# A change to a kernel

A Trainium2 kernel in Tile for eight cores. Each change is traced through the code before it is run; then its result is given, and at the end why.

## The inputs

From the reference program:

~~~python
D_MODEL = 1024
BATCH = 1
SEQ = 1024
DEPTH = 1
RWKV_HEADS = 8
RWKV_HEAD_DIM = 64
RWKV_WIDTH = RWKV_HEADS * RWKV_HEAD_DIM
DECAY_LORA = 64
AAA_LORA = 64
GATE_LORA = 160
RWKV_SIZES = (RWKV_WIDTH, RWKV_WIDTH, RWKV_WIDTH, DECAY_LORA, AAA_LORA, GATE_LORA)
RWKV_COLS = sum(RWKV_SIZES)
RWKV_GN_EPS = 64e-5
LRU_WIDTH = 512
LRU_BLOCKS = 8
LRU_BLOCK_DIM = LRU_WIDTH // LRU_BLOCKS
CONV_WIDTH = 4
LRU_C = 8.0
ATTN_HEAD_DIM = 64
DILATION_PAIRS = ((128, 1), (512, 4), (2048, 16))
N_GROUPS = len(DILATION_PAIRS)
HEADS_PER_GROUP = 4
ATTN_HEADS = N_GROUPS * HEADS_PER_GROUP
ATTN_WIDTH = ATTN_HEADS * ATTN_HEAD_DIM
ATTN_OUT_WIDTH = HEADS_PER_GROUP * ATTN_HEAD_DIM
BLK = 128
N_BUCKETS = 32
MAX_DISTANCE = 2048
NEG_INF = -1e30
N_BRANCHES = 3
D_FF = 4 * D_MODEL
RMS_EPS = 1e-6
IN_SIZES = (RWKV_COLS, LRU_WIDTH, LRU_WIDTH, ATTN_WIDTH, ATTN_WIDTH, ATTN_WIDTH, N_BRANCHES * D_MODEL)
D_IN = sum(IN_SIZES)
kernel_name = 'hybrid_rwkv7_rglru_dilated_attn_block'
~~~

The reference program's inputs, by name, type and shape, before any split over the cores:

~~~text
x: bfloat16 [1, 1024, 1024]
rel_bias: bfloat16 [32, 12]
norm_mix_g: bfloat16 [1, 1024]
w_in: bfloat16 [1, 1024, 8224]
rwkv_mu: bfloat16 [1, 1824]
rwkv_w0: bfloat16 [1, 512]
rwkv_w_up: bfloat16 [1, 64, 512]
rwkv_a0: bfloat16 [1, 512]
rwkv_a_up: bfloat16 [1, 64, 512]
rwkv_g_up: bfloat16 [1, 160, 512]
rwkv_k_k: bfloat16 [1, 512]
rwkv_k_a: bfloat16 [1, 512]
rwkv_r_k: bfloat16 [1, 8, 64]
rwkv_ln_g: bfloat16 [1, 512]
rwkv_ln_b: bfloat16 [1, 512]
proj_a: bfloat16 [1, 512, 1024]
conv_w: bfloat16 [1, 4, 512]
conv_b: bfloat16 [1, 512]
lru_wa: bfloat16 [1, 8, 64, 64]
lru_ba: bfloat16 [1, 512]
lru_wx: bfloat16 [1, 8, 64, 64]
lru_bx: bfloat16 [1, 512]
lru_lambda: bfloat16 [1, 512]
proj_b: bfloat16 [1, 512, 1024]
q_norm_g: bfloat16 [1, 64]
k_norm_g: bfloat16 [1, 64]
proj_c: bfloat16 [1, 256, 1024]
w_out: bfloat16 [1, 1024, 1024]
norm_mlp_g: bfloat16 [1, 1024]
mlp_up: bfloat16 [1, 1024, 4096]
mlp_down: bfloat16 [1, 4096, 1024]
~~~

## The kernel

This version passes the check below. Parts that the changes do not touch are left out, as marked.

~~~python
import math
import ml_dtypes
import numpy as np
import concourse.bass as bass
from concourse import mybir
BF = mybir.dt.bfloat16
F32 = mybir.dt.float32
AF = mybir.ActivationFunctionType
OP = mybir.AluOpType
GROUPS = [list(range(8))]
KAP = math.exp(-0.5)
NP_BF = ml_dtypes.bfloat16
CORES = ("core_a", "core_b", "hbm")
L0, L1 = 1152, 384
LT_ALL = L0 + 2 * L1
def input_shard_spec():
    row = (None, CORES)
    return {
        "rwkv_k_k": row,
        "rwkv_k_a": row,
        "rwkv_r_k": (None, CORES, None),
        "rwkv_ln_g": row,
# ... lines 23 to 31 left out
def _t5(dist):
    d = np.maximum(dist, 0)
    large = 16 + (
        np.log(np.maximum(d, 1).astype(np.float32) / np.float32(16))
        / np.float32(math.log(2048 / 16))
        * np.float32(16)
    ).astype(np.int32)
    large = np.minimum(large, 31)
    return np.where(d < 16, d, large)
# ... lines 41 to 67 left out
def kernel(tc, ins, outs):
    nc = tc.nc
    out = outs[0][0]
    V, S, P, T = nc.vector, nc.scalar, nc.gpsimd, nc.tensor
# ... lines 72 to 91 left out
    def sb(shape, dt, name, tag=None, bufs=None):
        kw = {}
        if tag:
            kw["tag"] = tag
        if bufs:
            kw["bufs"] = bufs
        return pool.tile(shape, dt, name=name, **kw)
    def pg(name, dt=F32, n=512):
        return pp.tile([128, n], dt, name=name, tag="g", bufs=4)
    def pf(name, dt=F32, n=512):
        return pp.tile([128, n], dt, name=name, tag="f", bufs=2)
    def pw_(name, dt=F32, n=512):
        return pp.tile([128, n], dt, name=name, tag="w", bufs=2)
    def mm(o, lhsT, rhs, start=True, stop=True, skip=False):
        return T.matmul(o, lhsT=lhsT, rhs=rhs, start=start, stop=stop, skip_group_check=skip)
    def after(b, a, dep=None):
        tc.add_manual_dep(b.ins, a.ins.name, dep or order_dep, reason="order")
    wslot = lambda name, dt=BF, n=4096: wp.tile([128, n], dt, name=name, tag="w", bufs=10)
# ... lines 110 to 118 left out
    wlru = slot_c[:, 1024:2048].rearrange("p (i k c) -> p i k c", i=2, k=8)
    lora = slot_c[:, 2048:4096].rearrange("p (i c) -> p i c", i=4)
    wup, aup, gup1, gup2 = lora[0:65, 0], lora[0:65, 1], lora[:, 2], lora[0:32, 3]
# ... lines 122 to 140 left out
    prow2b = sb([13, 64], BF, "prow2b")
    wm = sb([128, 512], BF, "wm", tag="sq")
    V.memset(wm[:], 0.0)
    apid = nc.scalar.partition_id()
# ... lines 145 to 163 left out
    def cblk(i):
        return cb[:, i * 128 : (i + 1) * 128]
    ident = cblk(0)
    m_3 = cb[:, 128:512].rearrange("p (a t) -> p a t", a=3)
    m_lvl = {d: cblk(4 + i) for i, d in enumerate((1, 2, 4, 8, 16, 32, 64))}
    bd1, bdm, flip, cent, m_1t = (cblk(i) for i in range(11, 16))
    hT = sb([128, 8, 128], BF, "hT", tag="Reff")
    hp = sb([128, 8], BF, "hp")
    ss = sb([128, 4], F32, "ss")
    scr = sb([128, 1024], BF, "scr", tag="Tb", bufs=3)
    sq_act = S.activation(scr[:, 0:512], xs[:, 0:512], AF.Square, accum_out=ss[:, 0:1])
    for a_, b_ in ((slice(0, 3), mu3), (slice(3, 4), ins["rwkv_k_k"][:, :]), (slice(4, 5), ins["rwkv_k_a"][:, :])):
        after(lda(out=prow2[a_, :], in_=b_), sq_act)
    V.tensor_tensor_reduce(
        out=scr[:, 512:1024], in0=xs[:, 512:1024], in1=xs[:, 512:1024], scale=1.0, scalar=0.0,
        op0=OP.mult, op1=OP.add, accum_out=ss[:, 2:3],
    )
# ... lines 181 to 183 left out
    V.scalar_tensor_tensor(out=ms[:, 0:1], in0=ss[:, 2:3], scalar=1.0 / 1024, in1=ms[:, 0:1], op0=OP.mult, op1=OP.add)
# ... lines 185 to 197 left out
    for q in range(2):
        pt = pg("pt_x")
        for j in range(4):
            for e in range(2):
# ... lines 202 to 205 left out
        if q == 0:
# ... lines 207 to 209 left out
            )
        else:
            for j in range(4):
                ev_act = S.activation(hT[:, 4 + j, :], pt[:, j * 128 : (j + 1) * 128], AF.Copy, scale=par[:, 4 + j : 5 + j])
    epsr = sb([128, 1], F32, "epsr")
    epsg = sb([128, 1], F32, "epsg")
# ... lines 216 to 226 left out
    sp8 = sb([128, 8], F32, "sp8")
    S.activation(sp8[:], par[:, 8:16], AF.Square, accum_out=ss[:, 1:2])
    ps_p = pf("ps_p")
    after(mm(ps_p[:, 0:1], ones_f[:], ss[:, 1:2]), x_mm)
# ... lines 231 to 235 left out
    V.scalar_tensor_tensor(out=hp[:], in0=par[:, 8:16], scalar=rsp[:], in1=par[:, 0:8], op0=OP.mult, op1=OP.mult)
# ... lines 237 to 239 left out
        with tc.collective(replica_groups=GROUPS, stream="gx%d" % q, shared_outs=[ev], sems=1) as cc:
# ... lines 241 to 245 left out
    def cload(out, in_, eng=None):
        d = (eng or nc.sync).dma_start(out=out, in_=in_)
        tc.add_manual_dep(d.ins, chain[-3].ins.name, sync_dep, reason="throttle")
        chain.append(d)
    cload(wr[:, 0], in_=w_in_k[:, :, bass.ds(pid * 64, 64)])
    cload(gup1, in_=ins["rwkv_g_up"][0, 0:128, :])
    cload(gup2, in_=ins["rwkv_g_up"][0, 128:160, :])
    cload(wr[:, 2], in_=w_in_k[:, :, bass.ds(pid * 64 + 1024, 64)])
    def warm(n, src, behind):
        ps = pw_("ps_warm")
        for i in range(n):
            after(mm(ps[:], src[:, 0:128], src[:, 0:512], skip=True), behind)
    one_mu = sb([128, 6], F32, "one_mu")
    V.tensor_scalar(one_mu[:, 3:6], par[:, 16:19], -1.0, 1.0, op0=OP.mult, op1=OP.add)
    g1act = sb([128, 128], BF, "g1act")
    g2act = sb([32, 128], BF, "g2act")
    snd1 = sb([64, 8, 2, 128], BF, "snd1", tag="th")
    sndg = sb([64, 8, 128], BF, "sndg", tag="lf")
    rcv1 = slot_i[0:64, 0:2048].rearrange("p (q r t) -> p q r t", q=2, r=8)
    rcvg = slot_i[0:64, 2048:3072].rearrange("p (r t) -> p r t", r=8)
    tanh_last = [None]
    def lora_in(i, c0, m):
        zl = pg("zl")
        for k in range(8):
            mm(zl[0:m, 1:129], wl[:, k, c0 : c0 + m], hT[:, k, :], start=(k == 0), stop=(k == 7), skip=True)
        for k in range(8):
            mm(zl[0:m, 0:1], wl[:, k, c0 : c0 + m], hp[:, k : k + 1], start=False, stop=(k == 7), skip=True)
        t1 = sb([128, 128], F32, "lt1", tag="lt1", bufs=2)
        S.activation(t1[0:m, :], zl[0:m, 1:129], AF.Copy, scale=one_mu[0:m, 3 + i : 4 + i])
        f = sb([128, 128], F32, "lfx", tag="lfx", bufs=2)
        if i == 0:
            V.scalar_tensor_tensor(
                out=f[0:64], in0=zl[0:64, 0:128], scalar=par[0:64, 16:17], in1=t1[0:64], op0=OP.mult, op1=OP.add
            )
            V.scalar_tensor_tensor(
                out=aact[0:64, :], in0=zl[64:128, 0:128], scalar=par[64:128, 16:17], in1=t1[64:128], op0=OP.mult, op1=OP.add
            )
            S.activation(wact[0:64, :], f[0:64], AF.Tanh)
        else:
            V.scalar_tensor_tensor(
                out=f[0:m], in0=zl[0:m, 0:128], scalar=par[0:m, 16 + i : 17 + i], in1=t1[0:m], op0=OP.mult, op1=OP.add
            )
            tanh_last[0] = S.activation(f[0:m], f[0:m], AF.Tanh, scale=0.5)
            dst = g1act if i == 1 else g2act
            V.tensor_scalar(dst[:], f[0:m], 0.5, 0.5, op0=OP.mult, op1=OP.add)
    def lora_up(qi):
        pu = pg("pu")
        for h2 in range(4):
            o = pu[:, h2 * 128 : (h2 + 1) * 128]
            cs = slice(h2 * 128, (h2 + 1) * 128)
            if qi == 0:
                mm(o, wup[:, cs], wact[:])
            elif qi == 1:
                mm(o, aup[:, cs], aact[:])
            else:
                after(mm(o, gup1[:, cs], g1act[:], stop=False), z_last)
                mm(o, gup2[:, cs], g2act[:], start=False)
        if qi < 2:
            tu = sb([128, 512], F32, "tu", tag="f4", bufs=4)
            tu_act = S.activation(tu[:], pu[:], AF.Tanh, scale=0.5)
            for e in range(2):
                o_ = V.tensor_scalar(
                    snd1[:, e::2, qi, :],
                    tu[64 * e : 64 * e + 64, :].rearrange("p (h t) -> p h t", h=4),
                    0.5, 0.5, op0=OP.mult, op1=OP.add,
                )
            return o_
        for e in range(2):
            a_ = S.activation(
                sndg[:, e::2, :], pu[64 * e : 64 * e + 64, :].rearrange("p (h t) -> p h t", h=4), AF.Copy,
            )
        return a_
    lora_in(0, 0, 128)
    lora_up(0)
    snd1_op = lora_up(1)
    with tc.collective(replica_groups=GROUPS, stream="lo", shared_outs=[rcv1], sems=1) as cc:
        inc = cc.remote_dma_broadcast_einops(
            rcv1, snd1[:], remote_sem=cc.sems[0], rearrange="R p S q f -> S p q R f"
        )
        cc.wait_inc(cc.sems[0], inc, acquire=[rcv1])
    chain[:] = [snd1_op] * 3
    for row, n, src in (
        (0, 1, ins["rwkv_r_k"][0]), (1, 1, ins["rwkv_ln_g"][:, :]), (2, 1, ins["rwkv_ln_b"][:, :]),
        (3, 4, ins["conv_w"][0]), (7, 1, ins["conv_b"][:, :]), (8, 1, ins["lru_ba"][:, :]), (9, 1, ins["lru_bx"][:, :]),
        (10, 1, ins["lru_lambda"][:, :]), (11, 1, ins["q_norm_g"][:, :]), (12, 1, ins["k_norm_g"][:, :]),
    ):
        after(ldp(out=prow2b[row : row + n, :], in_=src), snd1_op)
    cload(cb[:, 128:], in_=c_cb[:, 128:])
    for i in range(2):
        cload(wlru[:, i], in_=w_in_k[:, :, bass.ds(pid * 64 + 1824 + i * 512, 64)])
    for i, (kind, g) in enumerate([(0, 0), (0, 1), (0, 2), (1, 1), (1, 2), (2, 1), (2, 2), (1, 0), (2, 0)]):
        cload(
            watt[:, :, i * 64 : (i + 1) * 64] if i < 7 else watt0[:, :, (i - 7) * 64 : (i - 6) * 64],
            w_in_k[:, :, bass.ds(hg * 64 + (2848 + 768 * kind + 256 * g), 64)],
        )
    cload(ohs, in_=c_oh[bass.ds(pid % 2, 1), :, :].rearrange("o b l -> (o b) l"))
    cload(
        tabl[0:32, :].unsqueeze(2),
        ins["rel_bias"][:, :].rearrange("b (g h) -> b g h", g=3)[:, :, bass.ds(hg, 1)],
    )
    for s in range(2):
        r = slice(64 * s, 64 * s + 64)
        cload(wa_bd[r, r], ins["lru_wa"][0, 0])
        cload(wx_bd[r, r], ins["lru_wx"][0, 0])
    for b in range(3):
        cload(wg[:, b], w_in_k[:, :, bass.ds(pid * 128 + 5152 + 1024 * b, 128)])
    cload(prow3[:], in_=ins["norm_mlp_g"].rearrange("o (k p) -> (o k) p", p=128))
    cload(idf[:], in_=c_id[:, :])
    lora_in(1, 128, 128)
    lora_in(2, 256, 32)
    t2_last = [None]
    def t2_mm(w, name, ps_of=None):
        ps = (ps_of or pg)(name)
        for k in range(8):
            for s in range(2):
                t2_last[0] = mm(
                    ps[64 * s : 64 * s + 64, :],
                    w[:, k, :], every[:, k, 4 * s : 4 * s + 4, :].rearrange("p r t -> p (r t)"), start=(k == 0), stop=(k == 7),
                )
        return ps
    lo, hi = slice(0, 64), slice(64, 128)
    lerp_act = {}
    z_rkv = {i: None for i in range(3)}
    def lerp(i):
        ps = z_rkv[i]
        t1 = sb([128, 512], F32, "t1", tag="f4", bufs=4)
        lerp_act[i] = S.activation(t1[:], ps[:], AF.Copy, scale=one_mu[:, i : i + 1])
        f = sb([128, 512], BF, "rkv%d" % i)
        ops = [
            V.scalar_tensor_tensor(
                out=f[:, 1:512], in0=ps[:, 0:511], scalar=pc(i), in1=t1[:, 1:512], op0=OP.mult, op1=OP.add
            ),
            V.tensor_copy(f[lo, 0:1], t1[lo, 0:1]),
            V.scalar_tensor_tensor(
                out=f[hi, 0:1], in0=ps[lo, 511:512], scalar=pc(i, lo), in1=t1[hi, 0:1], op0=OP.mult, op1=OP.add
            ),
        ]
        if i != 1:
            late(*ops)
        return f
    def late(*ops):
        for o in ops:
            after(o, bt_op)
    ps_p2 = pf("ps_p2")
    for e in range(2):
        mm(ps_p2[64 * e : 64 * e + 64, 0:5], prow2[:], ident[0:5, 0:5])
    pa2 = sb([128, 18], F32, "pa2")
    V.tensor_copy(pa2[:, 0:5], ps_p2[:, 0:5])
    def pc(i, r=slice(0, 128)):
        return pa2[r, i : i + 1]
    V.tensor_scalar(one_mu[:, 0:3], pa2[:, 0:3], -1.0, 1.0, op0=OP.mult, op1=OP.add)
    z_rkv[1] = t2_mm(wr[:, 1], "z_rkv", pg)
    z_rkv[0] = t2_mm(wr[:, 0], "z_rkv", pf)
    z_rkv[2] = t2_mm(wr[:, 2], "z_rkv", pf)
    z_last = t2_last[0]
    snd1_act = lora_up(2)
    with tc.collective(replica_groups=GROUPS, stream="lg", shared_outs=[rcvg], sems=1) as cc:
        inc = cc.remote_dma_broadcast_einops(
            rcvg, sndg[:], remote_sem=cc.sems[0], rearrange="R p S f -> S p R f"
        )
        cc.wait_inc(cc.sems[0], inc, acquire=[rcvg])
    f_k = lerp(1)
    sq = sb([128, 512], BF, "sq", tag="sq")
    S.activation(sq[:], f_k[:], AF.Square, scale=pc(3))
    ps_ss = pg("ps_ss")
    mm(ps_ss[:], bd1, sq[:])
    lag = sb([128, 3, 512], BF, "lag")
    def lag_copy(qi):
        src = rcvg if qi == 2 else rcv1[:, qi]
        for s in range(2):
            o_ = V.tensor_copy(
                lag[64 * s : 64 * s + 64, qi].rearrange("p (r t) -> p r t", r=4), src[:, 4 * s : 4 * s + 4, :]
            )
            if qi == 2:
                late(o_)
    lag_copy(0)
    lam, aa, gg = lag[:, 0, :], lag[:, 1, :], lag[:, 2, :]
    Gc = sb([128, 512], F32, "Gc", tag="f4", bufs=4)
    V.tensor_tensor_scan(
        out=Gc[:], data0=rmask[:].rearrange("p a b -> p (a b)"), data1=lam, initial=0.0, op0=OP.mult, op1=OP.add
    )
    G4 = Gc[:].rearrange("p (q t) -> p q t", q=4)
    X = sb([128, 512], F32, "X", tag="f4", bufs=4)
    V.scalar_tensor_tensor(
        out=X[:].rearrange("p (q t) -> p q t", q=4), in0=G4[:, :, 127:128].to_broadcast([128, 4, 128]),
        scalar=-0.5, in1=G4, op0=OP.mult, op1=OP.add,
    )
    X3 = sb([128, 512], F32, "X3", tag="f4", bufs=4)
    V.tensor_sub(X3[:], X[:], lam)
    e1 = sb([128, 512], BF, "e1", tag="e1")
    e2 = sb([128, 512], BF, "e2", tag="e2")
    e3 = sb([128, 512], BF, "e3", tag="e3")
    set6 = S.preload_act_table_set("natural_log_exp_and_others")
    after(set6, tanh_last[0])
    e_acts = [
        S.activation(e3[:], X3[:], AF.Exp, scale=-KAP),
        S.activation(e2[:], X[:], AF.Exp, scale=KAP),
    ]
    for e in e_acts:
        after(e, set6)
    def wload(src, a, b, name, m=4, t=None):
        t = wslot(name)[:] if t is None else t
        v = t[:, 0 : a * b].rearrange("p (a b) -> p a b", a=a)
        m = min(m, a)
        for i in range(m):
            cload(v[:, i * a // m : (i + 1) * a // m], src[:, i * a // m : (i + 1) * a // m])
        return v
    ssc = sb([128, 512], F32, "ssc", tag="ssc")
    V.tensor_scalar_max(ssc[:], ps_ss[:], 1e-24)
    inv = ssc
    a6 = S.activation(inv[:], ssc[:], AF.Ln, scale=float(2**17))
    kk_act = S.activation(inv[:], inv[:], AF.Exp, scale=-0.5, bias=lnc[:])
    e_acts.append(S.activation(e1[:], X[:], AF.Exp, scale=-KAP))
    after(e_acts[-1], kk_act)
    kkn = sb([128, 512], BF, "kkn", tag="kkn")
    V.scalar_tensor_tensor(out=kkn[:], in0=f_k[:], scalar=pc(3), in1=inv[:], op0=OP.mult, op1=OP.mult)
    AR = sb([128, 4, 2, 128], BF, "AR")
    def q4(t):
        return t.rearrange("p (q t) -> p q t", q=4)
    V.scalar_tensor_tensor(
        out=AR[:, :, 0, :], in0=q4(kkn[:]), scalar=-1.0, in1=q4(e3[:]), op0=OP.mult, op1=OP.mult
    )
    bk = sb([128, 512], BF, "bk", tag="bk")
    lag_copy(1)
    V.tensor_mul(bk[:], kkn[:], aa)
    Bt = sb([128, 512], BF, "Bt")
    bt_op = V.tensor_mul(Bt[:], bk[:], e2[:])
    LT = slot_h[:, 0 : 1024].rearrange("p (a b) -> p a b", a=8)
    Mb = slot_h[:, 1024 : 2048].rearrange("p (a b) -> p a b", a=8)
    MTb = slot_h[:, 2048 : 3072].rearrange("p (a b) -> p a b", a=8)
    idr = ident.unsqueeze(1).to_broadcast([128, 4, 128])
    def c4(t):
        return t.rearrange("p (c t) -> p c t", c=4)
    Tb = sb([128, 8, 128], BF, "Tb", tag="Tb", bufs=3)
    TbT = sb([128, 8, 128], BF, "TbT", tag="Tb", bufs=3)
    for h in range(2):
        hs = slice(64 * h, 64 * h + 64)
        cs = slice(4 * h, 4 * h + 4)
        pl = pg("ps_L")
        for q in range(4):
            mm(pl[:, q * 128 : (q + 1) * 128], AR[hs, q, 0, :], Bt[hs, q * 128 : (q + 1) * 128])
        V.tensor_tensor(out=Tb[:, cs, :], in0=c4(pl[:]), in1=m_lvl[1].unsqueeze(1).to_broadcast([128, 4, 128]), op=OP.mult)
        pl = pg("ps_LT")
        for q in range(4):
            lvl_mm = mm(pl[:, q * 128 : (q + 1) * 128], Bt[hs, q * 128 : (q + 1) * 128], AR[hs, q, 0, :])
        lt_act = S.activation(LT[:, cs, :], c4(pl[:]), AF.Copy)
        V.tensor_tensor(out=TbT[:, cs, :], in0=c4(pl[:]), in1=m_1t.unsqueeze(1).to_broadcast([128, 4, 128]), op=OP.mult)
        V.tensor_tensor(out=Mb[:, cs], in0=Tb[:, cs, :], in1=idr, op=OP.add)
        V.tensor_tensor(out=MTb[:, cs], in0=TbT[:, cs, :], in1=idr, op=OP.add)
    AX = slot_h[:, 3072 : 4096].rearrange("p (a b) -> p a b", a=8)
    Btok = slot_i[:, 3072 : 3584].rearrange("p (a b) -> p a b", a=8)
    Ktok = slot_i[:, 3584 : 4096].rearrange("p (a b) -> p a b", a=8)
    Vtok = slot_j[:, 0 : 512].rearrange("p (a b) -> p a b", a=8)
    def tok_copies():
        for src, dst in ((f_v, Vtok), (None, AX), (Bt, Btok), (Kt, Ktok)):
            pt = pg("pt_tok", BF)
            for q in range(4):
                i_ = AR[:, q, 0, :] if src is None else src[:, q * 128 : (q + 1) * 128]
                T.transpose(pt[:, q * 128 : (q + 1) * 128], i_, ident)
            o = (AX[:, :, 0:64] if dst is AX else dst[:]).rearrange("p (s q) j -> p q s j", s=2)
            S.activation(o, pt[:].rearrange("p (q s j) -> p q s j", q=4, s=2), AF.Copy)
    RT = slot_i[:, 0 : 3072].rearrange("p (a c b) -> p a c b", a=8, c=3)
    def masked_a(c):
        s, q = c // 4, c % 4
        hs = slice(64 * s, 64 * s + 64)
        pa = pg("ps_A")
        mm(pa[:, 0:128], Bt[hs, q * 128 : (q + 1) * 128], AR[hs, q, 1, :])
        mm(pa[:, 128:384], Kt[hs, q * 128 : (q + 1) * 128], AR[hs, q, :, :])
        V.tensor_tensor(
            out=RT[:, c], in0=pa[:, 0:384].rearrange("p (a t) -> p a t", a=3), in1=m_3, op=OP.mult
        )
    def par_cols(t, d, e):
        return t.rearrange("p (n e d) -> p n e d", e=2, d=d)[:, :, e, :]
    def par_cols4(t, d, e):
        return t.rearrange("p c (n e d) -> p c n e d", e=2, d=d)[:, :, :, e, :]
    tbs = {}
    def level_t(d, h):
        nb = 64 // d
        if h == 0:
            tbs[d] = sb([128, 8, 128], BF, "Tb", tag="Tb", bufs=3)
            P.memset(tbs[d][:], 0.0)
        pt = pg("ps_T")
        for c in range(4):
            mm(
# ... lines 530 to 533 left out
        if nb == 1:
# ... lines 535 to 537 left out
            )
        else:
            o = V.tensor_tensor(
                out=par_cols4(tbs[d][:, hs, :], d, 0), in0=pt[:, 0:256].rearrange("p (c n d) -> p c n d", c=4, d=d),
# ... lines 542 to 544 left out
    def level_m(d, h):
        hs = slice(4 * h, 4 * h + 4)
        tb = tbs[d]
        ps = pg("ps_M")
        def cv(a, c):
            return ps[:, a + c * 64 : a + (c + 1) * 64].rearrange("p (n d) -> p n d", d=d)
        def hv(a):
            return ps[:, a : a + 256].rearrange("p (c n d) -> p c n d", c=4, d=d)
        mm(hv(256), ident, par_cols4(MTb[:, hs], d, 1), skip=True)
        if d < 64:
            mm(hv(0), ident, par_cols4(Mb[:, hs], d, 0), start=False, skip=True)
            for c in range(4):
                g = 4 * h + c
                mm(cv(0, c), MTb[:, g, :], par_cols(tb[:, g, :], d, 0), start=False, skip=True)
        for c in range(4):
            g = 4 * h + c
            last = mm(cv(256, c), tb[:, g, :], par_cols(MTb[:, g, :], d, 1), start=False, skip=True)
        act = None
        if d < 64:
            act = S.activation(par_cols4(Mb[:, hs], d, 0), hv(0), AF.Copy)
        if h == 0:
            S.activation(par_cols4(MTb[:, hs], d, 1), hv(256), AF.Copy)
        else:
            V.tensor_copy(par_cols4(MTb[:, hs], d, 1), hv(256))
        return last, act
    level_t(2, 0)
# ... lines 571 to 574 left out
    level_t(4, 1)
    f_r = lerp(0)
    f_v = lerp(2)
    one_ka = sb([128, 1], F32, "one_ka")
    o_ = V.tensor_scalar(one_ka[:], pc(4), -1.0, 1.0, op0=OP.mult, op1=OP.add)
    km = sb([128, 512], BF, "km")
    late(o_, V.tensor_scalar(km[:], aa, pc(4), one_ka[:], op0=OP.mult, op1=OP.add))
    V.tensor_mul(km[:], km[:], f_k[:])
    Kt = sb([128, 512], BF, "Kt")
    V.tensor_mul(Kt[:], km[:], e2[:])
    V.tensor_mul(AR[:, :, 1, :], q4(f_r[:]), q4(e1[:]))
    lag_copy(2)
    em = sb([128, 4], F32, "em")
    em_act = S.activation(em[:].unsqueeze(2), G4[:, :, 127:128], AF.Exp, scale=-0.5 * KAP)
    after(em_act, kk_act)
    em64 = sb([64, 8], F32, "em64")
    late(V.tensor_copy(em64[:, 0:4], em[lo, :]), V.tensor_copy(em64[:, 4:8], em[hi, :]))
# ... lines 592 to 594 left out
    for e in range(2):
        after(mm(ps_p2b[64 * e : 64 * e + 64, 0:13], prow2b[:], ident[0:13, 0:13]), lvl_mm)
    V.tensor_copy(pa2[:, 5:18], ps_p2b[:, 0:13])
    hb = sb([128, 2], F32, "hb")
    V.tensor_scalar_mul(hb[:], pa2[:, 13:15], 0.5)
    c1 = sb([128, 4], F32, "c1")
    V.scalar_tensor_tensor(out=c1[:, 0:1], in0=pc(15), scalar=-1.0, in1=pc(15), op0=OP.mult, op1=OP.max)
    after(S.activation(c1[:, 0:1], c1[:, 0:1], AF.Exp, scale=-1.0), lt_act)
    one_t = ones_f[:, 0:1]
    sp_act = S.activation(c1[:, 0:1], c1[:, 0:1], AF.Ln, bias=one_t)
    V.tensor_scalar(c1[:, 1:2], pc(15), -1.0, 0.0, op0=OP.mult, op1=OP.max)
    V.tensor_add(c1[:, 2:3], c1[:, 0:1], c1[:, 1:2])
    V.tensor_scalar_mul(c1[:, 3:4], c1[:, 2:3], 4.0)
    V.tensor_scalar_mul(c1[:, 2:3], c1[:, 2:3], -4.0)
    nc1, pc1 = c1[:, 2:3], c1[:, 3:4]
    set11 = S.preload_act_table_set("gelu_apprx_tanh_and_others")
    for e in e_acts + [em_act, kk_act, sp_act]:
        after(set11, e)
    tanhs = []
    def tanh_act(*a, **kw):
        d = S.activation(*a, **kw)
        after(d, set11)
        tanhs.append(d)
    xc, tha, thx, tn = (slot_g[:, 512 * i : 512 * (i + 1)] for i in range(4))
    gy = sb([128, 512], BF, "gy")
    psx = pw_("z_xb")
    def lru_z(w, ps):
        res = []
        for k in range(8):
            for s in range(2):
                res.append(mm(
                    ps[64 * s : 64 * s + 64, :], w[:, k, :],
                    every[:, k, 4 * s : 4 * s + 4, :].rearrange("p r t -> p (r t)"), start=(k == 0), stop=(k == 7),
                ))
        return res
    for m_ in lru_z(wlru[:, 0], psx):
        after(m_, z_last)
    S.activation(zx[:, 3:515], psx[:], AF.Copy)
    late(V.tensor_copy(zx[hi, 0:3], psx[lo, 509:512]))
    for i in range(4):
        pfb = pw_("ps_f")
        after(mm(pfb[0:3, 0:480], tabl[:], ohs[:, i * 480 : (i + 1) * 480]), lvl2_mm)
        after(S.activation(fb[:, i * 480 : (i + 1) * 480], pfb[0:3, 0:480], AF.Copy), lvl2_act)
    scr_b = nc.dram_tensor("scr_bias", [3, LT_ALL], BF)
    nc.sync.dma_start(out=scr_b[:, :], in_=fb)
    B0 = sb([128, 2, 640], BF, "B0")
    B12 = sb([128, 2, 256], BF, "B12")
    sap = scr_b[:, :]
    for r in range(2):
        nc.sync.dma_start(out=B0[:, r], in_=bass.AP(tensor=sap.tensor, offset=2 - 2 * r, ap=[[4, 128], [1, 640]]))
        nc.sync.dma_start(
            out=B12[:, r],
            in_=bass.AP(tensor=sap.tensor, offset=(1 + r) * LT_ALL + L0 + r * L1, ap=[[1, 128], [1, 256]]),
        )
    psy = pw_("z_yb")
    yb_mms = lru_z(wlru[:, 1], psy)
    gy_act = S.activation(gy[:], psy[:], AF.Copy)
    xcb = sb([128, 512], BF, "xcb")
    conv_ops = [V.tensor_scalar(xc[:], zx[:, 0:512], pc(8), pc(12), op0=OP.mult, op1=OP.add)]
    for i in range(1, 4):
        o = xcb[:] if i == 3 else xc[:]
        conv_ops.append(
            V.scalar_tensor_tensor(out=o, in0=zx[:, i : i + 512], scalar=pc(8 + i), in1=xc[:], op0=OP.mult, op1=OP.add)
        )
    pga = pw_("ps_ga")
    ga_mm = mm(pga[:], wa_bd[:], xcb[:])
    tanh_act(tha[:], pga[:], AF.Tanh, scale=0.5, bias=hb[:, 0:1])
    pgx = pw_("ps_gx")
    gx_mm = mm(pgx[:], wx_bd[:], xcb[:])
    tanh_act(thx[:], pgx[:], AF.Tanh, scale=0.5, bias=hb[:, 1:2])
    tanh_act(tn[:], tha[:], AF.Tanh, scale=pc1, bias=pc1)
    tanh_act(gy[:], gy[:], AF.Gelu_apprx_tanh)
    set6b = S.preload_act_table_set("natural_log_exp_and_others")
# ... lines 668 to 685 left out
    last, act = level_m(64, 1)
    for m_ in yb_mms:
        after(m_, last)
    px = pg("ps_x2")
    for c in range(8):
        mm(px[:, c * 64 : (c + 1) * 64], RT[:, c, 1, :], Vtok[:, c, :])
    S.activation(AX[:, :, 64:128], px[:].rearrange("p (c j) -> p c j", c=8), AF.Copy)
    for m_ in (ga_mm, gx_mm):
        after(m_, last)
    WZ = slot_j[:, 512 : 1536].rearrange("p (a b) -> p a b", a=8)
    for h in range(2):
        hs = slice(4 * h, 4 * h + 4)
        pw = pg("ps_wz")
        for c in range(4):
            mm(pw[:, c * 128 : (c + 1) * 128], MTb[:, 4 * h + c, :], AX[:, 4 * h + c, :])
        if h == 0:
            S.activation(WZ[:, hs], pw[:].rearrange("p (c t) -> p c t", c=4), AF.Copy)
        else:
            V.tensor_copy(WZ[:, hs], pw[:].rearrange("p (c t) -> p c t", c=4))
    rk = km
    V.tensor_mul(rk[:], f_r[:], km[:])
    rkw = sb([128, 128], BF, "rkw")
    V.tensor_scalar_mul(rkw[:], bd1, pc(5))
    pb = pg("ps_b")
    mm(pb[:], rkw[:], rk[:])
    bv = sb([128, 512], BF, "bv", tag="sq")
    V.tensor_mul(bv[:], pb[:], f_v[:])
    gA = sb([128, 512], BF, "gA", tag="e1")
    V.tensor_scalar_mul(gA[:], gg, pc(6))
    gB = sb([128, 512], BF, "gB", tag="e2")
    V.scalar_tensor_tensor(out=gB[:], in0=bv[:], scalar=pc(7), in1=gg, op0=OP.add, op1=OP.mult)
    PT = slot_j[0:64, 3072 : 3584].rearrange("p (a b) -> p a b", a=8)
    pP = pg("ps_P")
    for c in range(8):
        o = pP[0:64, c * 64 : (c + 1) * 64]
        mm(o, ident[:, 0:64], ident[:, 0:64], start=True, stop=False)
        mm(o, WZ[:, c, 0:64], Btok[:, c, :], start=False)
    pt_act = S.activation(PT, pP[0:64, :].rearrange("p (c j) -> p c j", c=8), AF.Copy)
    pQ = pg("ps_Q")
    for c in range(8):
        o = pQ[0:64, c * 64 : (c + 1) * 64]
        mm(o, Btok[:, c, :], WZ[:, c, 64:128], start=(c == 0), stop=False, skip=True)
        mm(o, Ktok[:, c, :], Vtok[:, c, :], start=False, stop=True, skip=True)
    after(set11, pt_act)
    Reff = slot_j[:, 1536 : 2560].rearrange("p (a b) -> p a b", a=8)
# ... lines 731 to 733 left out
    for h in range(2):
        pr = pg("ps_R")
        for c in range(4):
            o = pr[0:64, c * 128 : (c + 1) * 128]
            mm(o, ident[:, 64 * h : 64 * h + 64], AR[:, c, 1, :], start=True, stop=False)
            mm(o, WZ[:, 4 * h + c, 0:64], RT[:, 4 * h + c, 0, :], start=False)
        V.tensor_copy(Reff[lo, 4 * h : 4 * h + 4, :], pr[0:64, :].rearrange("p (c t) -> p c t", c=4))
    pY = pg("ps_Y")
    for c in range(8):
        s, q = c // 4, c % 4
        o = pY[64 * s : 64 * s + 64, q * 128 : (q + 1) * 128]
        mm(o, WZ[:, c, 64:128], RT[:, c, 0, :], start=(q == 0), stop=False, skip=True)
        mm(o, Vtok[:, c, :], RT[:, c, 2, :], start=False, stop=(c == 0), skip=True)
    for c in range(7):
        o = pQ[0:64, c * 64 : (c + 1) * 64]
        if c > 0:
            mm(o, PT[:, c, :], Tst[lo, c, :], start=False, stop=True, skip=True)
        V.tensor_scalar_mul(Tst[lo, c + 1, :], o, sig[:, c : c + 1])
        s, q = (c + 1) // 4, (c + 1) % 4
        mm(
            pY[64 * s : 64 * s + 64, q * 128 : (q + 1) * 128], Tst[:, c + 1, :], Reff[:, c + 1, :],
            start=False, stop=True, skip=True,
        )
    ysb = sb([128, 512], BF, "ysb", tag="e3")
    ysb_act = S.activation(ysb[:], pY[:], AF.Copy)
    pyc = pg("ps_yc")
    mm(pyc[:], cent, ysb[:])
    ysq = sb([128, 512], BF, "ysq", tag="kkn")
    ysq_act = S.activation(ysq[:], pyc[:], AF.Square)
    pvr = pg("ps_vr")
    mm(pvr[:], bdm, ysq[:])
    rstd = sb([128, 512], F32, "rstd", tag="f4", bufs=4)
    gn_act = S.activation(rstd[:], pvr[:], AF.Ln, bias=epsg[:])
    rstb = sb([128, 512], BF, "rstb", tag="bk")
    after(gn_act, set6b)
    gn_act2 = S.activation(rstb[:], rstd[:], AF.Exp, scale=-0.5)
    snda = sb([128, 512], BF, "snda", tag="e3")
    V.tensor_mul(snda[:], pyc[:], rstb[:])
    V.tensor_mul(snda[:], snda[:], gA[:])
# ... lines 773 to 781 left out
    def a2a(dst, src, stream):
        with tc.collective(replica_groups=GROUPS, stream=stream, shared_outs=[dst], sems=1) as cc:
            inc = cc.remote_dma_broadcast_einops(
                dst, src, remote_sem=cc.sems[0], rearrange="R p S f -> S p R f"
            )
            cc.wait_inc(cc.sems[0], inc, acquire=[dst])
# ... lines 788 to 792 left out
    V.scalar_tensor_tensor(out=m2[:], in0=la2[:], scalar=1.0, in1=tn[:], op0=OP.add, op1=OP.mult)
# ... lines 794 to 820 left out
    rq = sb([128, 28], F32, "rq")
    def rms(c0, c1_):
        v = rq[:, c0:c1_]
        l_ = S.activation(v, ssq[:, c0:c1_], AF.Ln, scale=1.0 / 64, bias=epsr[:])
        return l_, S.activation(v, v, AF.Exp, scale=-0.5)
# ... lines 826 to 859 left out
    V.scalar_tensor_tensor(out=gqk[:], in0=pc(16), scalar=0.125, in1=pc(17), op0=OP.mult, op1=OP.mult)
    QT = slot_e[0:64, 0:1536].rearrange("p (a b c) -> p a b c", a=3, b=4)
    KT = slot_e[0:64, 1536:2560].rearrange("p (a b c) -> p a b c", a=2, b=4)
    K0T = slot_e[0:64, 2560:3584]
    def tr4(c0, w, perm):
        pt = pf("pt_a")
        for ti in range(4):
            mm(pt[0:w, ti * 128 : (ti + 1) * 128], zn[:, ti, c0 : c0 + w], perm)
        return pt
# ... lines 869 to 876 left out
    pt = pp.tile([128, 1024], BF, name="pt_a0", tag="f", bufs=2)
# ... lines 878 to 885 left out
    def att_dims(ti):
        n = ti % 2
        n0 = 640 if n else 512
        n1 = 256 if n else 128
        return ti // 2, n, n0, n1, n0 + 2 * n1, (512 * n - 128 if n else 0), ti // 2 * 2
    def att_logits(ti, ring):
        rp, n, n0, n1, tot, k0, kt0 = att_dims(ti)
        lg = lg2[:, ti % 2]
# ... lines 894 to 923 left out
        V.tensor_reduce(out=nm[:], in_=mx[:, 0 : ng + 1], axis=mybir.AxisListType.X, op=OP.max)
# ... lines 925 to 937 left out
    def att_pv(ti, dg, ring):
# ... lines 939 to 942 left out
        for b0 in range(0, nb, 4):
# ... lines 944 to 949 left out
            else:
                S.activation(pT[:, b0 : b0 + bn].rearrange("p a b -> p (a b)"), pp_t[:, 0 : bn * 128], AF.Copy)
        pT_mms.append(pt_mm)
        vals = [V0[:, k0 // 128 + j, :] for j in range(n0 // 128)]
        for g in range(2):
            vals += [V12[:, kt0 + j, g, :] for j in range(n + 1)]
        pO = ring("ps_O")
        for b in range(nb):
            m_ = mm(pO[0:64, 0:128], vals[b], pT[:, b, :], start=(b == 0), stop=(b == nb - 1))
        V.tensor_copy(
            sndc8[:, 4 * n : 4 * n + 4, :].rearrange("p s f -> p (s f)").rearrange("p (q r) -> p q r", r=2)[:, :, rp],
            pO[0:64, 0:128],
        )
        return m_
    th = sb([128, 3, 1024], BF, "th", tag="th")
    gT = sb([128, 3, 8, 128], BF, "gT")
    def gate(b):
        for hf in range(2):
            pz = pw_("ps_g")
            for k in range(8):
                m_ = mm(
                    pz[:], wg[:, b, k, :], every[:, k, 4 * hf : 4 * hf + 4, :].rearrange("p r t -> p (r t)"),
                    start=(k == 0), stop=(k == 7),
                )
                after(m_, lvl_mm if b == 1 else (a0_mm, lg_mms[1])[hf] if b == 0 else (att_0, att_1)[hf])
            v = th[:, b, hf * 512 : (hf + 1) * 512]
            if b < 2:
                S.activation(v, pz[:], AF.Copy)
            else:
                after(S.activation(v, pz[:], AF.Tanh, scale=0.5), att_set)
        if b < 2:
            after(S.activation(th[:, b, :], th[:, b, :], AF.Tanh, scale=0.5), att_set)
        a2a(gT[:, b], th[:, b, :].rearrange("p (s f) -> p s f", s=8), "g%d" % b)
        return m_
    gate(1)
    dgs = [att_logits(0, pg), att_logits(1, pg)]
    gate(0)
    V.scalar_tensor_tensor(out=thx[:], in0=thx[:], scalar=1.0, in1=xcb[:], op0=OP.add, op1=OP.mult)
    lru_b = V.scalar_tensor_tensor(out=thx[:], in0=thx[:], scalar=0.5, in1=m2[:], op0=OP.mult, op1=OP.mult)
    V.tensor_tensor_scan(out=hh[lo], data0=la[lo], data1=thx[lo], initial=0.0, op0=OP.mult, op1=OP.add)
    hin = sb([128, 1], F32, "hin")
    V.tensor_copy(hin[hi], hh[lo, 511:512])
    V.tensor_tensor_scan(out=hh[hi], data0=la[hi], data1=thx[hi], initial=hin[hi], op0=OP.mult, op1=OP.add)
# ... lines 993 to 998 left out
    att_0 = att_pv(0, dgs[0], pf)
    dgs.append(att_logits(2, pg))
    att_1 = att_pv(1, dgs[1], pf)
    dgs.append(att_logits(3, pg))
    att_2 = att_pv(2, dgs[2], pf)
    gate(2)
# ... lines 1005 to 1007 left out
    def pload(nm, n):
        return wload(ins[nm][0].rearrange("(k p) c -> p k c", p=128), n, 1024, "w_" + nm)
# ... lines 1010 to 1012 left out
    def load_up(i, m, t=None):
        return wload(up[:, :, 512 * i : 512 * (i + 1)], 8, 512, "wu", m, t)
    wu = [load_up(i, 4) for i in range(4)]
    wu.append(load_up(4, 4, sb([128, 4096], BF, "wu_big", tag="big")[:]))
    wev = sb([128, 8192], BF, "wu_every", tag="every")
    wu += [load_up(5 + i, 4 - 2 * i, wev[:, 4096 * i : 4096 * (i + 1)]) for i in range(2)]
    wu.append(load_up(7, 2))
    dn = ins["mlp_down"][0].rearrange("(k p) c -> p k c", p=128)
    pieces = [(256 * i, 256) for i in range(4)]
    wd = []
    for c0, w in pieces:
        kk_ = 4096 // w
        wd.append([wload(dn[:, i * kk_ : (i + 1) * kk_, c0 : c0 + w], kk_, w, "wd", 2) for i in range(32 // kk_)])
    mT = sb([128, 8, 128], BF, "mT", tag="zk0")
    macc = [sb([128, 4, 128], BF, "macc%d" % q, tag="f4", bufs=4) for q in range(2)]
    n_in = [0, 0]
    def proj(b, q, w, src, n_k, ps_of):
        ps = ps_of("ps_y%d%d" % (b, q))
        for R in range(4):
            c0 = (4 * q + R) * 128
            for k in range(n_k):
                m_ = mm(ps[:, R * 128 : (R + 1) * 128], w[:, k, c0 : c0 + 128], src(k), start=(k == 0), stop=(k == n_k - 1))
                after(m_, p_last[-1])
        rs_ = slice(4 * q, 4 * q + 4)
        n_in[q] += 1
        o = macc[q][:] if n_in[q] == 1 else sb([128, 4, 128], BF, "mc", tag="zn", bufs=1)[:]
        V.scalar_tensor_tensor(out=o, in0=gT[:, b, rs_, :], scalar=1.0, in1=c4(ps[:]), op0=OP.add, op1=OP.mult)
        if n_in[q] > 1:
            V.tensor_add(macc[q][:] if n_in[q] == 2 else mT[:, rs_, :], macc[q][:], o)
        p_last.append(m_)
    src_a = lambda k: rcva[:, 2 * k, :]
    src_b = lambda k: rcvb[:, 2 * k, :]
# ... lines 1045 to 1058 left out
    proj(0, 1, pja, src_a, 4, pw_)
    po = [pg("ps_o%d" % n) for n in range(2)]
    ps_p3 = pp.tile([128, 64], BF, name="ps_p3", tag="f", bufs=2)
    after(T.transpose(ps_p3[:, 0:8], prow3[:], ident[0:8, 0:8]), lvl_mm)
    V.tensor_copy(par[:, 20:28], ps_p3[:, 0:8])
    x2 = sb([128, 1024], F32, "x2", tag="zq")
# ... lines 1065 to 1072 left out
    for n in range(2):
        ns = slice(n * 512, (n + 1) * 512)
        V.scalar_tensor_tensor(out=x2[:, ns], in0=po[n][:], scalar=0.5, in1=xs[:, ns], op0=OP.mult, op1=OP.add)
        pt = pg("pt_u")
        for j in range(4):
            T.transpose(pt[:, j * 128 : (j + 1) * 128], x2[:, (4 * n + j) * 128 : (4 * n + j + 1) * 128], idf[:])
        V.tensor_tensor(
            out=uT[:, 4 * n : 4 * n + 4, :], in0=pt[:].rearrange("p (k t) -> p k t", k=4),
            in1=par[:, 20 + 4 * n : 24 + 4 * n].unsqueeze(2).to_broadcast([128, 4, 128]), op=OP.mult,
        )
    for n in range(2):
        scr = sb([128, 512], BF, "scr2", tag="Tb", bufs=3)
        S.activation(scr[:], x2[:, n * 512 : (n + 1) * 512], AF.Square, accum_out=s2[:, n : n + 1])
    V.tensor_add(s2[:, 2:3], s2[:, 0:1], s2[:, 1:2])
    V.tensor_scalar(s2[:, 2:3], s2[:, 2:3], 1.0 / 1024, 1e-6, op0=OP.mult, op1=OP.add)
    V.reciprocal(s2[:, 3:4], s2[:, 2:3])
    hid = sb([128, 32, 128], BF, "hid", tag="gyb")
    for i in range(8):
        pu = pg("ps_u")
        for j in range(4):
            for k in range(8):
                mm(
                    pu[:, j * 128 : (j + 1) * 128], wu[i][:, k, j * 128 : (j + 1) * 128], uT[:, k, :],
                    start=(k == 0), stop=(k == 7),
                )
        rl = sb([128, 512], BF, "rl", tag=("kkn", "bk")[i % 2])
        S.activation(rl[:], pu[:], AF.Relu)
        V.tensor_mul(hid[:, 4 * i : 4 * i + 4].rearrange("p a b -> p (a b)"), rl[:], rl[:])
    fin_a, fin_b = wslot("fin_a"), wslot("fin_b")
    for pi, (c0, w) in enumerate(pieces):
        ps = pg("ps_d%d" % pi)
        kk_ = 4096 // w
        for k in range(32):
            mm(ps[:, 0:w], hid[:, k, :], wd[pi][k // kk_][:, k % kk_, :], start=(k == 0), stop=(k == 31))
        xo = sb([128, 512], BF, "xo", tag=("e1", "e2", "e3", "sq")[pi])
        V.scalar_tensor_tensor(
            out=xo[:, 0:w], in0=ps[:, 0:w], scalar=s2[:, 3:4], in1=x2[:, c0 : c0 + w], op0=OP.mult, op1=OP.add
        )
        fin = (fin_a, fin_b)[pi // 2][:, 2048 * (pi % 2) : 2048 * (pi % 2 + 1)].rearrange("p (r f) -> p r f", r=8)
        with tc.collective(replica_groups=GROUPS, stream="fin", shared_outs=[fin], sems=1) as cc:
            inc = cc.remote_dma_broadcast_einops(
                fin, xo[:, 0:w], remote_sem=cc.sems[0], repeat="R p f -> S p R f"
            )
            cc.wait_inc(cc.sems[0], inc, acquire=[fin])
        nc.sync.dma_start(out=out[:, c0 : c0 + w].rearrange("(r p) c -> p r c", p=128), in_=fin)
    es.close()
~~~

## The check

Each version is built for the chip and then run in the instruction-level simulator with its race detector on. The run must end, and the outputs must be finite and agree with the reference within bounds. A version can fail by a data race, a semaphore race, a deadlock, NaN or inf, wrong values, a read of memory that it has not written, or a refusal by the build. The simulator fills memory that was never written with NaN and refuses most reads of bytes that still belong to an earlier tile. Tile gives a tile its slot at its first write; tiles of one tag take their slots in the order in which the code first writes them, while other ready work may be reordered; a deadlock over slots is found when the kernel is built.

## Change 1, to the kernel above

~~~diff
--- before.py
+++ after.py
@@ -288,6 +288,7 @@
             tanh_last[0] = S.activation(f[0:m], f[0:m], AF.Tanh, scale=0.5)
             dst = g1act if i == 1 else g2act
             V.tensor_scalar(dst[:], f[0:m], 0.5, 0.5, op0=OP.mult, op1=OP.add)
+    g_ops, sg_ops = [], []
     def lora_up(qi):
         pu = pg("pu")
         for h2 in range(4):
@@ -298,7 +299,7 @@
             elif qi == 1:
                 mm(o, aup[:, cs], aact[:])
             else:
-                after(mm(o, gup1[:, cs], g1act[:], stop=False), z_last)
+                g_ops.append(mm(o, gup1[:, cs], g1act[:], stop=False))
                 mm(o, gup2[:, cs], g2act[:], start=False)
         if qi < 2:
             tu = sb([128, 512], F32, "tu", tag="f4", bufs=4)
@@ -314,6 +315,7 @@
             a_ = S.activation(
                 sndg[:, e::2, :], pu[64 * e : 64 * e + 64, :].rearrange("p (h t) -> p h t", h=4), AF.Copy,
             )
+            sg_ops.append(a_)
         return a_
     lora_in(0, 0, 128)
     lora_up(0)
@@ -358,18 +360,20 @@
         ps = (ps_of or pg)(name)
         for k in range(8):
             for s in range(2):
-                t2_last[0] = mm(
+                t2_last.append(mm(
                     ps[64 * s : 64 * s + 64, :],
                     w[:, k, :], every[:, k, 4 * s : 4 * s + 4, :].rearrange("p r t -> p (r t)"), start=(k == 0), stop=(k == 7),
-                )
+                ))
         return ps
     lo, hi = slice(0, 64), slice(64, 128)
-    lerp_act = {}
+    lerp_act, lerp_op = {}, {}
     z_rkv = {i: None for i in range(3)}
     def lerp(i):
         ps = z_rkv[i]
         t1 = sb([128, 512], F32, "t1", tag="f4", bufs=4)
         lerp_act[i] = S.activation(t1[:], ps[:], AF.Copy, scale=one_mu[:, i : i + 1])
+        if i != 1:
+            after(lerp_act[i], kk_act)
         f = sb([128, 512], BF, "rkv%d" % i)
         ops = [
             V.scalar_tensor_tensor(
@@ -380,12 +384,13 @@
                 out=f[hi, 0:1], in0=ps[lo, 511:512], scalar=pc(i, lo), in1=t1[hi, 0:1], op0=OP.mult, op1=OP.add
             ),
         ]
+        lerp_op[i] = ops[0]
         if i != 1:
             late(*ops)
         return f
     def late(*ops):
         for o in ops:
-            after(o, bt_op)
+            after(o, mt_op)
     ps_p2 = pf("ps_p2")
     for e in range(2):
         mm(ps_p2[64 * e : 64 * e + 64, 0:5], prow2[:], ident[0:5, 0:5])
@@ -397,7 +402,8 @@
     z_rkv[1] = t2_mm(wr[:, 1], "z_rkv", pg)
     z_rkv[0] = t2_mm(wr[:, 0], "z_rkv", pf)
     z_rkv[2] = t2_mm(wr[:, 2], "z_rkv", pf)
-    z_last = t2_last[0]
+    z_last = t2_last[-1]
+    z2_mms = t2_last[-16:]
     snd1_act = lora_up(2)
     with tc.collective(replica_groups=GROUPS, stream="lg", shared_outs=[rcvg], sems=1) as cc:
         inc = cc.remote_dma_broadcast_einops(
@@ -408,7 +414,11 @@
     sq = sb([128, 512], BF, "sq", tag="sq")
     S.activation(sq[:], f_k[:], AF.Square, scale=pc(3))
     ps_ss = pg("ps_ss")
-    mm(ps_ss[:], bd1, sq[:])
+    ss_mm = mm(ps_ss[:], bd1, sq[:])
+    for m_ in z2_mms[8:]:
+        after(m_, ss_mm)
+    for m_ in g_ops:
+        after(m_, z_last)
     lag = sb([128, 3, 512], BF, "lag")
     def lag_copy(qi):
         src = rcvg if qi == 2 else rcv1[:, qi]
@@ -421,9 +431,10 @@
     lag_copy(0)
     lam, aa, gg = lag[:, 0, :], lag[:, 1, :], lag[:, 2, :]
     Gc = sb([128, 512], F32, "Gc", tag="f4", bufs=4)
-    V.tensor_tensor_scan(
+    gc_op = V.tensor_tensor_scan(
         out=Gc[:], data0=rmask[:].rearrange("p a b -> p (a b)"), data1=lam, initial=0.0, op0=OP.mult, op1=OP.add
     )
+    after(gc_op, lerp_op[1])
     G4 = Gc[:].rearrange("p (q t) -> p q t", q=4)
     X = sb([128, 512], F32, "X", tag="f4", bufs=4)
     V.scalar_tensor_tensor(
@@ -455,6 +466,8 @@
     inv = ssc
     a6 = S.activation(inv[:], ssc[:], AF.Ln, scale=float(2**17))
     kk_act = S.activation(inv[:], inv[:], AF.Exp, scale=-0.5, bias=lnc[:])
+    for a_ in sg_ops:
+        after(a_, kk_act)
     e_acts.append(S.activation(e1[:], X[:], AF.Exp, scale=-KAP))
     after(e_acts[-1], kk_act)
     kkn = sb([128, 512], BF, "kkn", tag="kkn")
@@ -491,7 +504,7 @@
         lt_act = S.activation(LT[:, cs, :], c4(pl[:]), AF.Copy)
         V.tensor_tensor(out=TbT[:, cs, :], in0=c4(pl[:]), in1=m_1t.unsqueeze(1).to_broadcast([128, 4, 128]), op=OP.mult)
         V.tensor_tensor(out=Mb[:, cs], in0=Tb[:, cs, :], in1=idr, op=OP.add)
-        V.tensor_tensor(out=MTb[:, cs], in0=TbT[:, cs, :], in1=idr, op=OP.add)
+        mt_op = V.tensor_tensor(out=MTb[:, cs], in0=TbT[:, cs, :], in1=idr, op=OP.add)
     AX = slot_h[:, 3072 : 4096].rearrange("p (a b) -> p a b", a=8)
     Btok = slot_i[:, 3072 : 3584].rearrange("p (a b) -> p a b", a=8)
     Ktok = slot_i[:, 3584 : 4096].rearrange("p (a b) -> p a b", a=8)
@@ -627,8 +640,8 @@
                     every[:, k, 4 * s : 4 * s + 4, :].rearrange("p r t -> p (r t)"), start=(k == 0), stop=(k == 7),
                 ))
         return res
-    for m_ in lru_z(wlru[:, 0], psx):
-        after(m_, z_last)
+    for i, m_ in enumerate(lru_z(wlru[:, 0], psx)):
+        after(m_, z_last if i < 8 else lvl_mm)
     S.activation(zx[:, 3:515], psx[:], AF.Copy)
     late(V.tensor_copy(zx[hi, 0:3], psx[lo, 509:512]))
     for i in range(4):
@@ -1099,16 +1112,16 @@
         S.activation(rl[:], pu[:], AF.Relu)
         V.tensor_mul(hid[:, 4 * i : 4 * i + 4].rearrange("p a b -> p (a b)"), rl[:], rl[:])
     fin_a, fin_b = wslot("fin_a"), wslot("fin_b")
-    for pi, (c0, w) in enumerate(pieces):
-        ps = pg("ps_d%d" % pi)
-        kk_ = 4096 // w
+    for oi, (pi, c0, w) in enumerate([(0, 0, 256), (1, 256, 256), (2, 512, 256), (3, 768, 128), (3, 896, 128)]):
+        ps = pg("ps_d%d" % oi)
+        kk_, wo_ = 16, c0 % 256
         for k in range(32):
-            mm(ps[:, 0:w], hid[:, k, :], wd[pi][k // kk_][:, k % kk_, :], start=(k == 0), stop=(k == 31))
-        xo = sb([128, 512], BF, "xo", tag=("e1", "e2", "e3", "sq")[pi])
+            mm(ps[:, 0:w], hid[:, k, :], wd[pi][k // kk_][:, k % kk_, wo_ : wo_ + w], start=(k == 0), stop=(k == 31))
+        xo = sb([128, 512], BF, "xo", tag=("e1", "e2", "e3", "sq", "xcb")[oi])
         V.scalar_tensor_tensor(
             out=xo[:, 0:w], in0=ps[:, 0:w], scalar=s2[:, 3:4], in1=x2[:, c0 : c0 + w], op0=OP.mult, op1=OP.add
         )
-        fin = (fin_a, fin_b)[pi // 2][:, 2048 * (pi % 2) : 2048 * (pi % 2 + 1)].rearrange("p (r f) -> p r f", r=8)
+        fin = (fin_a, fin_b)[pi // 2][:, 8 * (c0 % 512) : 8 * (c0 % 512 + w)].rearrange("p (r f) -> p r f", r=8)
         with tc.collective(replica_groups=GROUPS, stream="fin", shared_outs=[fin], sems=1) as cc:
             inc = cc.remote_dma_broadcast_einops(
                 fin, xo[:, 0:w], remote_sem=cc.sems[0], repeat="R p f -> S p R f"
~~~

### Trace

1. The hunks, in order:
   - `g_ops, sg_ops` are new Python lists. `lora_up(2)` stores its four `gup1` matmuls (PSUM tag "g") and its two evacuations into `sndg`.
   - `t2_mm` appends to `t2_last` instead of replacing entry 0.
   - `lerp_act[0]` and `lerp_act[2]` gain an edge on `kk_act`; `lerp_op` is recorded.
   - `late` names `mt_op` instead of `bt_op`.
   - `z_last = t2_last[-1]` and `z2_mms = t2_last[-16:]`.
   - `ss_mm` is named. `z2_mms[8:]` go behind `ss_mm`, and `g_ops` go behind `z_last`.
   - `gc_op` goes behind `lerp_op[1]`; `sg_ops` go behind `kk_act`; `mt_op` is recorded.
   - In `lru_z(wlru[:, 0], psx)`, the first 8 matmuls wait for `z_last` and the other 8 for `lvl_mm`.
   - The output loop has five pieces instead of four, with new weight columns, `xo` tags and `fin` ranges.

2. List contents. `t2_last` starts as `[None]`. Three `t2_mm` calls of 8 x 2 matmuls give 49 entries. `t2_last[-16:]` is exactly the set for `wr[:, 2]`, k = 0..7, s = 0..1. `z2_mms[8:]` covers k = 4..7, and its last member is `z_last`, so `None` is never used.

3. Does `late` reach an undefined `mt_op`? The first `lerp` call is `lerp(1)`, which skips `late` through `if i != 1`. `lag_copy(0)` and `lag_copy(1)` also skip it. `lerp(0)`, `lerp(2)`, `lag_copy(2)` and the `zx` copy all come after the `h` loop. The name then holds the h = 1 addition into `MTb`. It closes.

4. Can the `late` edges stall what `mt_op` needs? `mt_op` needs `TbT`, which needs `pl`, `Bt` and `AR[:, :, 0]`. Those come from `f_k`, `e2`, `e3` and `lag_copy(1)`, none of them late. The "f" banks holding `z_rkv[0]` and `z_rkv[2]` are released by `lerp(0)` and `lerp(2)`. Nothing on the way to `mt_op` takes an "f" bank, because `ps_L` and `ps_LT` are tag "g". No cycle here.

5. Tag "f4" with four slots: two `tu`, `t1` of lerp 1, `Gc`, `X`, `X3`, then `t1` of lerps 0 and 2. `X` and `X3` take the `tu` slots, the next `t1` takes the first `t1`'s slot, and the last can take `X3`'s once `e3` has read it. The edge on `kk_act` is compatible: `kk_act` reads `inv`, tag "ssc". Closed.

6. `gc_op` behind `lerp_op[1]` orders Vector behind Vector. `lerp_op[1]` reads `z_rkv[1]` and its `t1`, neither depending on `Gc`. Closed by `f_k = lerp(1)` preceding the scan.

7. Next, the edges around `ss_mm`. The code order of relevant "g" tiles is `z_rkv[1]`, then `pu` of `lora_up(2)`, then `ps_ss`. Each is one 2 KiB bank out of `bufs=4`. The first write of `pu` is the h2 = 0 matmul `mm(o, gup1[:, cs], g1act[:], stop=False)`, which is `g_ops[0]`. The first and only write of `ps_ss` is `ss_mm = mm(ps_ss[:], bd1, sq[:])`.

8. Could the data path to `ss_mm` itself need the second half of `z_rkv[2]`? It needs `sq`, hence `f_k`, hence `z_rkv[1]`, a separate matmul set. By data alone the split is sound: 8 matmuls of `z_rkv[2]`, then `ss_mm`, then the remaining 8. The interruption writes another bank, so accumulation bits are untouched. The Trainium skill's PSUM page scopes `first_mm` to the output's own bank and quadrants.

9. Does the slot order agree with this? Tiles of one tag receive slots at their first writes, in code order. So `ss_mm` cannot be placed before `g_ops[0]` has given `pu` its slot. The new edges give these relations:
   - `after(m_, z_last)` for `g_ops`: `g_ops[0]` waits for `z_last`.
   - `after(m_, ss_mm)` for `z2_mms[8:]`: `z_last`, the last member, waits for `ss_mm`.
   - Tag "g" order: `ss_mm`, first writer of `ps_ss`, follows `g_ops[0]`, first writer of `pu`.

   The loop is `g_ops[0]` -> `z_last` -> `ss_mm` -> `g_ops[0]`. Four free banks do not help, because order, not capacity, blocks `ps_ss`.

10. Is a way out present? The second matmul, `mm(o, gup2[:, cs], g2act[:], start=False)`, writes `pu` without a manual edge. It accumulates onto the same `o`, so it follows the `gup1` matmul and cannot be the first write. Moving the `g_ops` edges textually after `ss_mm` does not move `pu` behind `ps_ss`; `snd1_act = lora_up(2)` remains earlier. The old code had `g_ops` behind `z_last` too, but no edge from `z_last` to a later "g" tile, so the order was satisfiable. The loop stays closed.

11. Do backward edges already exist legally? `yb_mms` wait for `last`, created later, but `psy` is tag "w" and `last` writes tag "g"; the later "w" tiles are not needed by `last`. That shows a backward edge as such is accepted, while the new one closes a loop through the tag "g" order of `pu` and `ps_ss`.

12. `sg_ops` behind `kk_act`: `pu` would be held until `ps_ss` is read, needing two "g" banks beyond `z_rkv[1]`. That alone fits four banks.

13. `lru_z`: the second half waits for `lvl_mm`, a tag "g" matmul of the h = 1 pass, which needs nothing from `psx`. Closed by the separate "w" tag.

14. Output loop. All `pieces` have width 256, so `kk_ = 16` and two `wd` tiles each. At c0 = 0, `wo_` = 0 and `fin_a` covers 0:2048. At 256 it covers 2048:4096. At 512, `fin_b` covers 0:2048. At 768, `wo_` = 0 and the range is 2048:3072. At 896, `wo_` = 128 and the range is 3072:4096. Ranges are disjoint, and each holds 8 x w elements. k = 31 reads `wd[pi][1][:, 15]`. The "xcb" tag reuses a [128, 512] bf16 tile whose printed readers are the LRU stage. Closed.

15. Weighing: the arithmetic and index changes hold. The only fault is the loop in step 9, which consists of two explicit edges and the tag order and exists on every schedule. The forecast is a deadlock found while the kernel is built, before any simulated instruction.

Verdict before the run: it deadlocks (chance of passing: 12 in 100).

### Result

The version deadlocked.

~~~text
concourse.bass_interp.DeadlockException: Deadlock detected!
Core 0, ins I-427, InstMatmult from kernel.py::106 deadlocked waiting for instruction I-460, InstMatmult from kernel.py::106 to start in instruction I-427
Core 0, ins I-428, InstMatmult from kernel.py::106 deadlocked waiting for instruction I-460, InstMatmult from kernel.py::106 to start in instruction I-428
Core 0, ins I-431, InstMatmult from kernel.py::106 deadlocked waiting for instruction I-460, InstMatmult from kernels/tile_own_1
~~~

## Trying a fix

Step 9 found it: I-460 is probably `ss_mm`; I-427, I-428 and I-431 fit `z2_mms[8:]`; the message is cut at the third entry. A repair must put `ps_ss` ahead of the gate `pu` in tag "g". Moving `lora_up(2)` with its collective keeps every new edge.

~~~diff
--- before.py
+++ after.py
@@ -405,10 +405,4 @@
     z_last = t2_last[-1]
     z2_mms = t2_last[-16:]
-    snd1_act = lora_up(2)
-    with tc.collective(replica_groups=GROUPS, stream="lg", shared_outs=[rcvg], sems=1) as cc:
-        inc = cc.remote_dma_broadcast_einops(
-            rcvg, sndg[:], remote_sem=cc.sems[0], rearrange="R p S f -> S p R f"
-        )
-        cc.wait_inc(cc.sems[0], inc, acquire=[rcvg])
     f_k = lerp(1)
     sq = sb([128, 512], BF, "sq", tag="sq")
@@ -418,4 +412,10 @@
     for m_ in z2_mms[8:]:
         after(m_, ss_mm)
+    snd1_act = lora_up(2)
+    with tc.collective(replica_groups=GROUPS, stream="lg", shared_outs=[rcvg], sems=1) as cc:
+        inc = cc.remote_dma_broadcast_einops(
+            rcvg, sndg[:], remote_sem=cc.sems[0], rearrange="R p S f -> S p R f"
+        )
+        cc.wait_inc(cc.sems[0], inc, acquire=[rcvg])
     for m_ in g_ops:
         after(m_, z_last)
~~~

The order becomes `z_rkv[1]`, `ps_ss`, gate `pu`: `ss_mm` needs only `sq`, then `z_last` runs, then `g_ops`. The later `ps_L` follows a `pu` that can start. `pu` keeps its bank until `kk_act`, which reads nothing from it, so four banks suffice. `rcvg` is still announced before `lag_copy(2)`. The remaining risk is a second cycle through left-out lines, or a fault in the five-piece output loop that the deadlock hid. Chance of passing: 83 in 100.

The patched version passed the check.

The pass confirms that writing `ps_ss` before the gate `pu` breaks the loop; it was not run on a chip. The patch cures the fault and keeps every edge of the change. It gives up only the earlier place of `lora_up(2)` and its collective in the code; the "g" tiles from `ps_L` on still follow a `pu` that waits for `z_last`, as before. The words "must put" above are too strong: taking out the edges on `ss_mm` would break the loop too, at the price of that part of the change. Another existing tag for that `pu` might also serve, untested; a new tag would find no bank, because tags "g", "f" and "w" already take 4 + 2 + 2 = 8. No run tested the output loop alone.

## Why change 1 failed

The check states the deciding rule: tiles of one tag are first written in the order in which the code writes them. A manual edge that asks for the opposite order cannot be met, however many banks are free. Before the change `pu` already stood ahead of `ps_ss`, and its `gup1` matmuls already waited for `z_last`. What protected these lines was that nothing held `z_last` behind `ss_mm`. The printed message shows only matmuls that wait for a later one to start, which fits the edge on `ss_mm`; the part of the tag order is borne out by the patch, which changes that order and keeps the edges.

On a chip. The build stops while the instructions are being ordered, so no program exists and nothing reaches a chip.

The trace in hindsight. The forecast was right, and by the real cause. Step 9 decided it; step 10 closed the way out through the `gup2` matmul, and step 8 showed that data alone allows the split. Steps 8 to 10 hold. Step 4 is wrong that nothing on the way to `mt_op` takes an "f" bank: `f_k` needs `pa2`, copied from `ps_p2`, and `ps_L` comes in tag "g" after `pu`, whose `gup1` matmuls wait for `z_rkv[2]`. Both are "f" tiles, but `z_rkv[2]` needs no bank that `lerp(0)` or `lerp(2)` must release, so the `late` edges still close no cycle.

The pass of the patched version also supports steps 3, 5, 6, 13 and 14 and the conclusion of step 4, since it keeps `mt_op`, the `kk_act` edge on the late lerps, the split `lru_z` and the five output pieces. It does not test the bank count of step 12, because there `pu` is written after `ps_ss`. Step 14 could name only the printed readers of `xcb`.

To carry over. When a manual edge makes an instruction wait for one created later, follow the chain from that later instruction back through first-write order of its tile's tag, even when slots are free. Here an earlier "g" tile's first write waited for the very matmuls that had been put behind the later one.
